# One-layer hybrid block: S5 state space, differential attention, gated feed-forward network

A Trainium2 kernel in Tile, and a series of changes to it. Each change is traced through the code, then its result is given.

The kernel normalizes 512 tokens of width 2048, projects them, runs an S5 scan branch and a differential attention branch, mixes both through gates and ends with a gated feed-forward network. Each weight block of `linear` is streamed by `wchunk` through the pool `wp`, split into a high and a low part, and multiplied by TensorE into four `lin` banks that ScalarE or VectorE empties. Attention works in two halves of four heads: `qk_prep` loads projections from the DRAM tile `qk`, normalizes and transposes them, and the row loop forms scores, softmax and output with the PSUM tags `S`, `T` and `O`. The large activations sit in the slabs of the pool `sl` and, after attention, also of `late`, and `at` and `aw` are open only during attention. The framework derives all semaphores from tile accesses, and a tile that reuses a slot waits for the release of the earlier one.

## The inputs

The reference program's inputs, by name, type and shape:

~~~text
x: float32 [1, 512, 2048]
norm1_w: float32 [1, 2048]
w_in: float32 [1, 2048, 8192]
lam_re: float32 [1, 64, 64]
lam_im: float32 [1, 64, 64]
log_step: float32 [1, 64]
ssm_b_re: float32 [1, 64, 64, 16]
ssm_b_im: float32 [1, 64, 64, 16]
ssm_c_re: float32 [1, 64, 16, 64]
ssm_c_im: float32 [1, 64, 16, 64]
ssm_d: float32 [1, 1024]
w_glu: float32 [1, 1024, 1024]
b_glu: float32 [1, 1024]
q_norm_w: float32 [1, 64]
k_norm_w: float32 [1, 64]
lambda_q1: float32 [1, 64]
lambda_k1: float32 [1, 64]
lambda_q2: float32 [1, 64]
lambda_k2: float32 [1, 64]
subln_w: float32 [1, 128]
w_proj_ssm: float32 [1, 1024, 2048]
w_proj_attn: float32 [1, 1024, 2048]
w_out: float32 [1, 2048, 2048]
rel_bias: float32 [32, 8]
norm2_w: float32 [1, 2048]
w_ffn_gate: float32 [1, 2048, 5632]
w_ffn_up: float32 [1, 2048, 5632]
w_ffn_down: float32 [1, 5632, 2048]
~~~

## The kernel

This version passes the check below.

~~~python
import math
from contextlib import ExitStack, contextmanager
import concourse.bass as bass
import concourse.tile as tile
from concourse import mybir
from concourse.masks import make_identity
F32 = mybir.dt.float32
F32R = mybir.dt.float32r
I32 = mybir.dt.int32
AF = mybir.ActivationFunctionType
ALU = mybir.AluOpType
AX = mybir.AxisListType
PSUM = bass.MemoryType.PSUM
DRAM = bass.MemoryType.DRAM
P = 128
T = 512
D = 2048
NT = T // P
KD = D // P
SW = 1024
AW = 1024
DFF = 5632
NH = 8
NREL = 639
LAMBDA_INIT = 0.8 - 0.6 * math.exp(-0.3 * 0)
CK = 2
class Block:
    def __init__(self, ctx, tc, a):
        self.ctx, self.tc, self.nc, self.a = ctx, tc, tc.nc, a
        self.bands = [0, 10_000_000, 20_000_000]
        tc.cur_priority = self.bands[1]
        pool = lambda name, bufs, **kw: ctx.enter_context(tc.tile_pool(name=name, bufs=bufs, **kw))
        self.cst = pool("cst", 1)
        self.wp = pool("wp", 2)
        self.sl = pool("sl", 1)
        self.wk = pool("wk", 5)
        self.ps = pool("ps", 1, space=PSUM)
        self.dr = pool("dr", 1, space=DRAM)
        self.n = 0
    @contextmanager
    def band(self, i):
        old = self.tc.cur_priority
        self.tc.cur_priority = self.bands[i]
        yield
        self.bands[i] = self.tc.cur_priority
        self.tc.cur_priority = old
    def uid(self, s):
        self.n += 1
        return f"{s}_{self.n}"
    def work(self, shape=(P, T), dt=F32):
        return self.wk.tile(list(shape), dt, tag="wk", name=self.uid("wk"))
    def bank(self, tag):
        return self.ps.tile([P, T], F32, tag=tag, bufs={"lin": 4, "S": 2}.get(tag, 1), name=self.uid(tag))
    def any_bank(self, k):
        return self.bank("SSTO"[k % 4])
    def slab(self, tag, shape, dt):
        return self.sl.tile(list(shape), dt, tag=tag, name=self.uid(tag))
    def constants(self):
        nc, a = self.nc, self.a
        self.ident = self.cst.tile([P, P], F32, name="ident")
        make_identity(nc, self.ident)
        self.mask = self.cst.tile([P, 4, 2, 16], F32, name="mask")
        nc.vector.memset(self.mask, 0.0)
        nc.vector.memset(self.mask[0:64, :, 0, :], 1.0)
        nc.vector.memset(self.mask[64:128, :, 1, :], 1.0)
        self.nmask = self.cst.tile([P, 4, 2, 16], F32, name="nmask")
        nc.vector.tensor_scalar(self.nmask, self.mask, -1.0, None, op0=ALU.mult)
        self.d_skip = self.cst.tile([P, SW // P], F32, name="d_skip")
        nc.gpsimd.dma_start(self.d_skip, a["ssm_d"][0].rearrange("(t p) -> p t", p=P))
    def rsqrt(self, pool, v, n):
        nc = self.nc
        f = pool.tile([P, n], F32, tag=f"rs_f{n}", name=self.uid("rs"))
        yi = pool.tile([P, n], I32, tag=f"rs_i{n}", name=self.uid("rs"))
        t = pool.tile([P, n], F32, tag=f"rs_t{n}", name=self.uid("rs"))
        nc.vector.tensor_copy(f, v.bitcast(I32))
        nc.vector.tensor_scalar(yi, f, -0.5, 1597463007.0, op0=ALU.mult, op1=ALU.add)
        y = yi.bitcast(F32)
        for _ in range(3):
            nc.vector.tensor_tensor(t, y, y, op=ALU.mult)
            nc.vector.tensor_tensor(t, t, v, op=ALU.mult)
            nc.vector.tensor_scalar(t, t, -0.5, 1.5, op0=ALU.mult, op1=ALU.add)
            nc.vector.tensor_tensor(y, y, t, op=ALU.mult)
        return y
    def exp(self, pool, x, n):
        nc = self.nc
        new = lambda dt=F32: pool.tile([P, n], dt, name=self.uid("ex"))
        ts = nc.vector.tensor_scalar
        tt = nc.vector.tensor_tensor
        xc, k, r, p, q = new(), new(), new(), new(), new()
        ts(xc, x, -150.0, 150.0, op0=ALU.max, op1=ALU.min)
        ts(k, xc, 1.4426950408889634, 12582912.0, op0=ALU.mult, op1=ALU.add)
        ts(k, k, -12582912.0, None, op0=ALU.add)
        ts(q, k, -0.693359375, None, op0=ALU.mult)
        tt(r, xc, q, op=ALU.add)
        ts(q, k, 2.12194440e-4, None, op0=ALU.mult)
        tt(r, r, q, op=ALU.add)
        ts(p, r, 1.9875691500e-4, 1.3981999507e-3, op0=ALU.mult, op1=ALU.add)
        for c in (8.3334519073e-3, 4.1665795894e-2, 1.6666665459e-1, 5.0000001201e-1):
            tt(p, p, r, op=ALU.mult)
            ts(p, p, c, None, op0=ALU.add)
        tt(q, r, r, op=ALU.mult)
        tt(p, p, q, op=ALU.mult)
        tt(p, p, r, op=ALU.add)
        ts(p, p, 1.0, None, op0=ALU.add)
        h = new()
        ts(h, k, 0.5, 12582912.0, op0=ALU.mult, op1=ALU.add)
        ts(h, h, -12582912.0, None, op0=ALU.add)
        tt(k, k, h, op=ALU.subtract)
        for e in (h, k):
            ei = new(I32)
            ts(ei, e, 127.0, 8388608.0, op0=ALU.add, op1=ALU.mult)
            tt(p, p, ei.bitcast(F32), op=ALU.mult)
        return p
    def sincos(self, pool, th, n):
        nc = self.nc
        new = lambda: pool.tile([P, n], F32, name=self.uid("sc"))
        ts = nc.vector.tensor_scalar
        tt = nc.vector.tensor_tensor
        k, kh, r, q, z, sp, cp = new(), new(), new(), new(), new(), new(), new()
        ts(k, th, 0.6366197723675814, 12582912.0, op0=ALU.mult, op1=ALU.add)
        ts(k, k, -12582912.0, None, op0=ALU.add)
        ts(kh, k, 1.0 / 4096, 12582912.0, op0=ALU.mult, op1=ALU.add)
        ts(kh, kh, -12582912.0, 4096.0, op0=ALU.add, op1=ALU.mult)
        kl = new()
        tt(kl, k, kh, op=ALU.subtract)
        first = True
        for part in (1.5703125, 4.837512969970703125e-4, 7.54978995489188216e-8):
            for kk in (kh, kl):
                ts(q, kk, -part, None, op0=ALU.mult)
                tt(r, th if first else r, q, op=ALU.add)
                first = False
        tt(z, r, r, op=ALU.mult)
        ts(sp, z, -1.9515295891e-4, 8.3321608736e-3, op0=ALU.mult, op1=ALU.add)
        tt(sp, sp, z, op=ALU.mult)
        ts(sp, sp, -1.6666654611e-1, None, op0=ALU.add)
        tt(sp, sp, z, op=ALU.mult)
        tt(sp, sp, r, op=ALU.mult)
        tt(sp, sp, r, op=ALU.add)
        ts(cp, z, 2.443315711809948e-5, -1.388731625493765e-3, op0=ALU.mult, op1=ALU.add)
        tt(cp, cp, z, op=ALU.mult)
        ts(cp, cp, 4.166664568298827e-2, None, op0=ALU.add)
        tt(cp, cp, z, op=ALU.mult)
        tt(cp, cp, z, op=ALU.mult)
        ts(q, z, -0.5, 1.0, op0=ALU.mult, op1=ALU.add)
        tt(cp, cp, q, op=ALU.add)
        f, f2, odd, even, sg = new(), new(), new(), new(), new()
        ts(q, k, 0.25, 12582912.0, op0=ALU.mult, op1=ALU.add)
        ts(q, q, -12582912.0, 4.0, op0=ALU.add, op1=ALU.mult)
        tt(f, k, q, op=ALU.subtract)
        tt(f2, f, f, op=ALU.mult)
        ts(odd, f2, 1.0, None, op0=ALU.is_equal)
        ts(even, odd, -1.0, 1.0, op0=ALU.mult, op1=ALU.add)
        s, c = new(), new()
        tt(s, sp, even, op=ALU.mult)
        tt(q, cp, odd, op=ALU.mult)
        tt(s, s, q, op=ALU.add)
        tt(c, cp, even, op=ALU.mult)
        tt(q, sp, odd, op=ALU.mult)
        tt(c, c, q, op=ALU.add)
        two = new()
        ts(two, f2, 4.0, None, op0=ALU.is_equal)
        for out, v in ((s, -1.0), (c, 1.0)):
            ts(sg, f, v, None, op0=ALU.is_equal)
            tt(sg, sg, two, op=ALU.add)
            ts(sg, sg, -2.0, 1.0, op0=ALU.mult, op1=ALU.add)
            tt(out, out, sg, op=ALU.mult)
        return s, c
    def s5_params(self):
        nc, a, tc = self.nc, self.a, self.tc
        NJ = 32
        keep = lambda name, shape=(P, NJ): self.cst.tile(list(shape), F32, name=name)
        ts, tt = nc.vector.tensor_scalar, nc.vector.tensor_tensor
        with tc.tile_pool(name="s5p", bufs=1) as pool:
            new = lambda: pool.tile([P, NJ], F32, name=self.uid("sp"))
            nat = pool.tile([NJ, 3, P], F32, name="s5nat")
            ls = pool.tile([NJ, 2], F32, name="s5ls")
            nc.gpsimd.dma_start(nat[:, 0, :], a["lam_re"][0].rearrange("(j g) p -> j (g p)", g=2))
            nc.gpsimd.dma_start(nat[:, 1, :], a["lam_im"][0].rearrange("(j g) p -> j (g p)", g=2))
            nc.gpsimd.dma_start(ls, a["log_step"][0].rearrange("(j g) -> j g", g=2))
            nc.vector.tensor_copy(
                nat[:, 2, :].rearrange("j (g p) -> j g p", g=2), ls.unsqueeze(2).broadcast_to([NJ, 2, 64]))
            tp = self.bank("T")
            for i in range(3):
                nc.tensor.transpose(tp[:, i * NJ:(i + 1) * NJ], nat[:, i, :], self.ident[:NJ, :NJ])
            lr, li, lst = new(), new(), new()
            ts(lr, tp[:, 0:NJ], -1e-4, None, op0=ALU.min)
            nc.vector.tensor_copy(li, tp[:, NJ:2 * NJ])
            nc.vector.tensor_copy(lst, tp[:, 2 * NJ:3 * NJ])
            dt = self.exp(pool, lst, NJ)
            x, th = new(), new()
            tt(x, lr, dt, op=ALU.mult)
            tt(th, li, dt, op=ALU.mult)
            e = self.exp(pool, x, NJ)
            s, c = self.sincos(pool, th, NJ)
            self.mag = keep("mag")
            nc.vector.tensor_copy(self.mag, e)
            nr, ni, den, q = new(), new(), new(), new()
            tt(nr, e, c, op=ALU.mult)
            ts(nr, nr, -1.0, None, op0=ALU.add)
            tt(ni, e, s, op=ALU.mult)
            tt(den, lr, lr, op=ALU.mult)
            tt(q, li, li, op=ALU.mult)
            tt(den, den, q, op=ALU.add)
            rden = new()
            nc.vector.reciprocal(rden, den)
            self.fr, self.fi = keep("fr"), keep("fi")
            tt(self.fr, nr, lr, op=ALU.mult)
            tt(q, ni, li, op=ALU.mult)
            tt(self.fr, self.fr, q, op=ALU.add)
            tt(self.fr, self.fr, rden, op=ALU.mult)
            tt(self.fi, ni, lr, op=ALU.mult)
            tt(q, nr, li, op=ALU.mult)
            tt(self.fi, self.fi, q, op=ALU.subtract)
            tt(self.fi, self.fi, rden, op=ALU.mult)
            self.c16, self.s16 = keep("c16", (P, NJ, 16)), keep("s16", (P, NJ, 16))
            nc.vector.memset(self.c16[:, :, 0:1], 1.0)
            nc.vector.memset(self.s16[:, :, 0:1], 0.0)
            tmp = pool.tile([P, NJ, 8], F32, name="s5tmp")
            self.pw = []
            for m in range(9):
                n = 1 << m
                if n < 16:
                    cb = c.unsqueeze(2).broadcast_to([P, NJ, n])
                    sb = s.unsqueeze(2).broadcast_to([P, NJ, n])
                    c0, s0 = self.c16[:, :, 0:n], self.s16[:, :, 0:n]
                    c1, s1, w = self.c16[:, :, n:2 * n], self.s16[:, :, n:2 * n], tmp[:, :, 0:n]
                    tt(c1, c0, cb, op=ALU.mult)
                    tt(w, s0, sb, op=ALU.mult)
                    tt(c1, c1, w, op=ALU.subtract)
                    tt(s1, s0, cb, op=ALU.mult)
                    tt(w, c0, sb, op=ALU.mult)
                    tt(s1, s1, w, op=ALU.add)
                else:
                    pc, ps, nps = keep(f"pc{m}"), keep(f"ps{m}"), keep(f"nps{m}")
                    nc.vector.tensor_copy(pc, c)
                    nc.vector.tensor_copy(ps, s)
                    ts(nps, s, -1.0, None, op0=ALU.mult)
                    self.pw.append((n, pc, ps, nps))
                if m < 8:
                    c2, s2, w2 = new(), new(), new()
                    tt(c2, c, c, op=ALU.mult)
                    tt(w2, s, s, op=ALU.mult)
                    tt(c2, c2, w2, op=ALU.subtract)
                    tt(s2, c, s, op=ALU.mult)
                    ts(s2, s2, 2.0, None, op0=ALU.mult)
                    tt(w2, c2, c2, op=ALU.mult)
                    w3 = new()
                    tt(w3, s2, s2, op=ALU.mult)
                    ts(w2, w2, -1.0, None, op0=ALU.add)
                    tt(w2, w2, w3, op=ALU.add)
                    ts(w2, w2, -0.5, None, op0=ALU.mult)
                    for v in (c2, s2):
                        tt(w3, v, w2, op=ALU.mult)
                        tt(v, v, w3, op=ALU.add)
                    c, s = c2, s2
    def s5_pools(self, stack):
        e = lambda name, bufs: stack.enter_context(self.tc.tile_pool(name=name, bufs=bufs))
        self.s5a = e("s5a", 1)
        self.s5w = e("s5w", 8)
        self.s5s = e("s5s", 8)
    def s5_weights(self, t):
        nc, a, pool = self.nc, self.a, self.s5a
        tt = nc.vector.tensor_tensor
        js = slice(4 * t, 4 * t + 4)
        br = pool.tile([P, 4, 16], F32, tag="br", name=self.uid("br"))
        bi = pool.tile([P, 4, 16], F32, tag="bi", name=self.uid("bi"))
        for dst, src in ((br, a["ssm_b_re"]), (bi, a["ssm_b_im"])):
            nc.gpsimd.dma_start(dst, src[0, 8 * t:8 * t + 8].rearrange("(j g) p c -> (g p) j c", g=2))
        fr = self.fr[:, js].unsqueeze(2).broadcast_to([P, 4, 16])
        fi = self.fi[:, js].unsqueeze(2).broadcast_to([P, 4, 16])
        bb = pool.tile([P, 2, 4, 16], F32, tag="bb", name=self.uid("bb"))
        q = pool.tile([P, 4, 16], F32, tag="bq", name=self.uid("bq"))
        tt(bb[:, 0], br, fr, op=ALU.mult)
        tt(q, bi, fi, op=ALU.mult)
        tt(bb[:, 0], bb[:, 0], q, op=ALU.subtract)
        tt(bb[:, 1], bi, fr, op=ALU.mult)
        tt(q, br, fi, op=ALU.mult)
        tt(bb[:, 1], bb[:, 1], q, op=ALU.add)
        bh = pool.tile([P, 2, 4, 16], F32R, tag="bh", name=self.uid("bh"))
        bl = pool.tile([P, 2, 4, 16], F32, tag="bl", name=self.uid("bl"))
        nc.vector.tensor_copy(bh, bb)
        tt(bl, bb, bh.bitcast(F32), op=ALU.subtract)
        blk = pool.tile([P, 4, 2, 4, 32], F32, tag="blk", name=self.uid("blk"))
        for ri in range(2):
            for r in range(4):
                src = bh.bitcast(F32) if r % 2 == 0 else bl
                tt(blk[:, :, ri, r, :].rearrange("p q (g c) -> p q g c", g=2),
                   src[:, ri].unsqueeze(2).broadcast_to([P, 4, 2, 16]), self.mask, op=ALU.mult)
        BT = pool.tile([P, 4, 2, P], F32R, tag="BT", bufs=2, name=self.uid("BT"))
        for h in range(2):
            tp = self.bank("T")
            for q in range(2):
                for ri in range(2):
                    nc.tensor.transpose(tp[:, (2 * q + ri) * P:(2 * q + ri + 1) * P],
                                        blk[:, 2 * h + q, ri].rearrange("p r c -> p (r c)"), self.ident)
            nc.scalar.activation(BT[:, 2 * h:2 * h + 2].rearrange("p q r s -> p (q r s)"), tp, AF.Copy)
        cn = pool.tile([P, 2, 2, 64], F32, tag="cn", name=self.uid("cn"))
        for ri, src in enumerate((a["ssm_c_re"], a["ssm_c_im"])):
            for d in range(2):
                nc.gpsimd.dma_start(cn[:, ri, d, :], src[0, 8 * t:8 * t + 8].rearrange("g c p -> (g c) p"))
        CT = pool.tile([P, 2, P], F32, tag="CT", bufs=2, name=self.uid("CT"))
        tp = self.bank("T")
        for ri in range(2):
            nc.tensor.transpose(tp[:, ri * P:(ri + 1) * P], cn[:, ri].rearrange("p d s -> p (d s)"), self.ident)
            tt(CT[:, ri].rearrange("p (q g c) -> p q g c", q=4, g=2),
               tp[:, ri * P:(ri + 1) * P].rearrange("p (q g c) -> p q g c", q=4, g=2),
               self.mask if ri == 0 else self.nmask, op=ALU.mult)
        return BT, CT
    def s5_table(self, j):
        nc = self.nc
        c = self.s5w.tile([P, T], F32, tag="s5w", name=self.uid("c"))
        s = self.s5w.tile([P, T], F32, tag="s5w", name=self.uid("s"))
        nc.scalar.activation(c[:, 0:16], self.c16[:, j, :], AF.Copy)
        nc.scalar.activation(s[:, 0:16], self.s16[:, j, :], AF.Copy)
        for n, pc, ps, nps in self.pw:
            lo, hi = slice(0, n), slice(n, 2 * n)
            nc.scalar.activation(c[:, hi], c[:, lo], AF.Copy, scale=pc[:, j:j + 1])
            nc.scalar.activation(s[:, hi], s[:, lo], AF.Copy, scale=pc[:, j:j + 1])
            nc.vector.scalar_tensor_tensor(c[:, hi], s[:, lo], nps[:, j:j + 1], c[:, hi], op0=ALU.mult, op1=ALU.add)
            nc.vector.scalar_tensor_tensor(s[:, hi], c[:, lo], ps[:, j:j + 1], s[:, hi], op0=ALU.mult, op1=ALU.add)
        return c, s
    def s5_tile(self, t, u):
        nc = self.nc
        tt = nc.vector.tensor_tensor
        BT, CT = self.s5_weights(t)
        uh = self.s5w.tile([P, T], F32R, tag="s5w", name=self.uid("uh"))
        ul = self.s5w.tile([P, T], F32R, tag="s5w", name=self.uid("ul"))
        nc.scalar.activation(uh, u, AF.Copy)
        tt(ul, u, uh.bitcast(F32), op=ALU.subtract)
        ust = self.s5a.tile([P, 4, T], F32R, tag="ust", name=self.uid("ust"))
        for q in range(4):
            for r in range(4):
                nc.gpsimd.dma_start(ust[32 * r:32 * r + 32, q, :], (uh if r < 2 else ul)[32 * q:32 * q + 32, :])
        new = lambda: self.s5w.tile([P, T], F32, tag="s5w", name=self.uid("t"))
        states = []
        for q in range(4):
            j = 4 * t + q
            c, s = self.s5_table(j)
            bu = []
            for ri in range(2):
                b = self.bank("S")
                nc.tensor.matmul(b, BT[:, q, ri, :], ust[:, q, :], start=True, stop=True)
                bu.append(b)
            mag = self.mag[:, j:j + 1].broadcast_to([P, T])
            t1, t2 = new(), new()
            tt(t1, c, bu[0], op=ALU.mult)
            tt(t2, s, bu[1], op=ALU.mult)
            tt(t1, t1, t2, op=ALU.add)
            nc.vector.tensor_tensor_scan(t1, mag, t1, 0.0, op0=ALU.mult, op1=ALU.add)
            t3, t4 = new(), new()
            tt(t3, c, bu[1], op=ALU.mult)
            tt(t4, s, bu[0], op=ALU.mult)
            tt(t3, t3, t4, op=ALU.subtract)
            nc.vector.tensor_tensor_scan(t3, mag, t3, 0.0, op0=ALU.mult, op1=ALU.add)
            sr = self.s5s.tile([P, T], F32, tag="s5s", name=self.uid("sr"))
            si = self.s5s.tile([P, T], F32, tag="s5s", name=self.uid("si"))
            tt(sr, c, t1, op=ALU.mult)
            tt(t2, s, t3, op=ALU.mult)
            tt(sr, sr, t2, op=ALU.subtract)
            tt(si, s, t1, op=ALU.mult)
            tt(t4, c, t3, op=ALU.mult)
            tt(si, si, t4, op=ALU.add)
            states.append((sr, si))
        y = self.bank("O")
        for ri in range(2):
            for q in range(4):
                nc.tensor.matmul(y[32 * q:32 * q + 32, :], CT[:, ri, 32 * q:32 * q + 32], states[q][ri],
                                 start=(ri == 0), stop=(ri == 1))
        nc.vector.scalar_tensor_tensor(u, u, self.d_skip[:, t:t + 1], y, op0=ALU.mult, op1=ALU.add)
    def wchunk(self, w, k0, c0):
        nc = self.nc
        with self.band(0):
            raw = self.wp.tile([P, CK, T], F32, tag="raw", bufs=3, name=self.uid("raw"))
            nc.sync.dma_start(raw, w[k0 * P:(k0 + CK) * P, c0:c0 + T].rearrange("(k p) c -> p k c", p=P))
            hi = self.wp.tile([P, CK, T], F32R, tag="whi", name=self.uid("whi"))
            lo = self.wp.tile([P, CK, T], F32R, tag="wlo", name=self.uid("wlo"))
            nc.scalar.activation(hi, raw, AF.Copy)
            nc.vector.tensor_tensor(lo, raw, hi.bitcast(F32), op=ALU.subtract)
        return hi, lo
    def linear(self, form, w, nk, c0, x, evac, k0=0):
        nc = self.nc
        acc = [self.bank("lin") for _ in range(4)]
        for kc in range(nk // CK):
            hi, lo = self.wchunk(w, k0 + kc * CK, c0)
            with self.band(2):
                for kk in range(CK):
                    k = kc * CK + kk
                    xh, xl = x(k)
                    for b in range(4):
                        bs = slice(b * P, (b + 1) * P)
                        if form == "A":
                            pairs = ((xh[:, bs], hi[:, kk, :]), (xh[:, bs], lo[:, kk, :]), (xl[:, bs], hi[:, kk, :]))
                        else:
                            pairs = ((hi[:, kk, bs], xh), (hi[:, kk, bs], xl), (lo[:, kk, bs], xh))
                        for i, (l, r) in enumerate(pairs):
                            nc.tensor.matmul(acc[b], l, r, start=(k == 0 and i == 0), stop=(k == nk - 1 and i == 2))
        for b in range(4):
            evac(b, acc[b])
    def split(self, hi, lo, x):
        self.nc.scalar.activation(hi, x, AF.Copy)
        self.nc.vector.tensor_tensor(lo, x, hi.bitcast(F32), op=ALU.subtract)
    def split_scaled(self, hi, lo, x, s):
        self.nc.scalar.activation(hi, x, AF.Copy, scale=s)
        self.nc.vector.scalar_tensor_tensor(lo, x, s, hi.bitcast(F32), op0=ALU.mult, op1=ALU.subtract)
    def column(self, name, src, n):
        t = self.cst.tile([P, n], F32, name=name)
        self.nc.gpsimd.dma_start(t, src.rearrange("(k p) -> p k", p=P))
        return t
    def norm1(self):
        nc, a = self.nc, self.a
        x = a["x"][0].rearrange("(i p) d -> i p d", p=P)
        xs = [self.slab(tag, (P, 2, D), F32) for tag in ("s5", "s7")]
        with self.band(0):
            for i in range(NT):
                nc.sync.dma_start(xs[i // 2][:, i % 2, :], x[i])
        w1 = self.column("norm1_w", a["norm1_w"][0], KD)
        self.hT = [(self.slab("s1", (P, 8, T), F32R), self.slab("s3", (P, 8, T), F32R)),
                   (self.slab("s2", (P, 8, T), F32R), self.slab("s4", (P, 8, T), F32R))]
        ss = self.cst.tile([P, NT, 4], F32, name="ss1")
        for i in range(NT):
            xi = xs[i // 2][:, i % 2, :]
            for c in range(4):
                nc.scalar.activation(self.work(), xi[:, c * T:(c + 1) * T], AF.Square, accum_out=ss[:, i, c:c + 1])
            v = self.cst.tile([P, 1], F32, name=f"v1_{i}")
            nc.vector.tensor_reduce(v, ss[:, i, :], op=ALU.add, axis=AX.X)
            nc.vector.tensor_scalar(v, v, 1.0 / D, 1e-6, op0=ALU.mult, op1=ALU.add)
            r = self.rsqrt(self.cst, v, 1)
            nc.vector.tensor_scalar(xi, xi, r, None, op0=ALU.mult)
        for k in range(KD):
            tp = self.any_bank(k)
            for i in range(NT):
                nc.tensor.transpose(tp[:, i * P:(i + 1) * P], xs[i // 2][:, i % 2, k * P:(k + 1) * P], self.ident)
            hi, lo = self.hT[k // 8]
            self.split_scaled(hi[:, k % 8, :], lo[:, k % 8, :], tp, w1[:, k:k + 1])
    def pair(self, parts):
        return lambda k: (parts[k // 8][0][:, k % 8, :], parts[k // 8][1][:, k % 8, :])
    def attn_consts(self):
        nc, a = self.nc, self.a
        c = lambda name, shape: self.cst.tile(list(shape), F32, name=name)
        self.qw, self.kw, self.sw = c("qw", (P, 1)), c("kw", (P, 1)), c("sw", (P, 1))
        for dst, src in ((self.qw, a["q_norm_w"]), (self.kw, a["k_norm_w"])):
            for h in range(2):
                nc.gpsimd.dma_start(dst[64 * h:64 * h + 64, :], src[0].rearrange("(p o) -> p o", o=1))
        nc.gpsimd.dma_start(self.sw, a["subln_w"][0].rearrange("(p o) -> p o", o=1))
        nc.vector.tensor_scalar(self.qw, self.qw, 0.125, None, op0=ALU.mult)
        nc.vector.tensor_scalar(self.sw, self.sw, 1.0 - LAMBDA_INIT, None, op0=ALU.mult)
        self.nlam = c("nlam", (P, 1))
        self.strip = self.dr.tile([NH, P, 640], F32, name="strip")
        with self.tc.tile_pool(name="ac", bufs=1) as pool:
            lam = pool.tile([P, 4, 64], F32, name="lam4")
            for i, n in enumerate(("lambda_q1", "lambda_k1", "lambda_q2", "lambda_k2")):
                nc.gpsimd.dma_start(lam[:, i, :], a[n][0:1, :].broadcast_to([P, 64]))
            pr = pool.tile([P, 2, 64], F32, name="lampr")
            l4 = lam.rearrange("p (m q) d -> p m q d", q=2)
            nc.vector.tensor_tensor(pr, l4[:, :, 0, :], l4[:, :, 1, :], op=ALU.mult)
            sm = pool.tile([P, 2], F32, name="lamsm")
            nc.vector.tensor_reduce(sm, pr, op=ALU.add, axis=AX.X)
            e = self.exp(pool, sm, 2)
            nc.vector.tensor_tensor(self.nlam, e[:, 1:2], e[:, 0:1], op=ALU.subtract)
            nc.vector.tensor_scalar(self.nlam, self.nlam, -LAMBDA_INIT, None, op0=ALU.add)
            oh = pool.tile([32, 640], F32, name="onehot")
            rb = pool.tile([32, NH], F32, name="relb")
            nc.gpsimd.dma_start(oh, a["onehot"])
            nc.gpsimd.dma_start(rb, a["rel_bias"])
            row = pool.tile([NH, 640], F32, name="row")
            for c0 in (0, 320):
                tp = self.bank("O")
                nc.tensor.matmul(tp[:NH, :320], rb, oh[:, c0:c0 + 320], start=True, stop=True)
                nc.vector.tensor_copy(row[:, c0:c0 + 320], tp[:NH, :320])
            one = self.dr.tile([NH, 640], F32, name="strip_row")
            nc.gpsimd.dma_start(one, row)
            nc.gpsimd.dma_start(self.strip, one.unsqueeze(1).broadcast_to([NH, P, 640]))
    def attn_pools(self, stack):
        e = lambda name, bufs: stack.enter_context(self.tc.tile_pool(name=name, bufs=bufs))
        self.at = e("at", 2)
        self.aw = e("aw", 6)
    def awork(self, shape=(P, T)):
        return self.aw.tile(list(shape), F32, tag="aw", name=self.uid("aw"))
    def bias_tile(self, h):
        nc = self.nc
        t = self.at.tile([P, T], F32, tag="bias", bufs=4, name=self.uid("bias"))
        s = self.strip[h]
        nc.gpsimd.dma_start(t, bass.AP(tensor=s.tensor, offset=s.offset + 127, ap=[[639, P], [1, T]]))
        nc.vector.memset(t[0:64, 448:512], -1e30)
        return t
    def qk_prep(self, src, w):
        nc = self.nc
        out = self.at.tile([P, 4, T], F32, tag="qk", bufs=4, name=self.uid("qk"))
        v = self.at.tile([P, NT * 8], F32, tag="v8", name=self.uid("v8"))
        grp = lambda t: t.rearrange("p (g d) -> p g d", d=64)
        zs = []
        for i in range(NT):
            z = self.at.tile([P, T], F32, tag="z", bufs=4, name=self.uid("z"))
            nc.gpsimd.dma_start(z, src[:, i, :])
            sq = self.awork()
            nc.scalar.activation(sq, z, AF.Square)
            nc.vector.tensor_reduce(v[:, 8 * i:8 * i + 8], grp(sq), op=ALU.add, axis=AX.X)
            zs.append(z)
        nc.vector.tensor_scalar(v, v, 1.0 / 64, 1e-6, op0=ALU.mult, op1=ALU.add)
        r = self.rsqrt(self.at, v, NT * 8)
        for i, z in enumerate(zs):
            nc.vector.tensor_tensor(grp(z), grp(z), r[:, 8 * i:8 * i + 8].unsqueeze(2).broadcast_to([P, 8, 64]), op=ALU.mult)
            tp = self.bank("T")
            for h in range(4):
                nc.tensor.transpose(tp[:, h * P:(h + 1) * P], z[:, h * P:(h + 1) * P], self.ident)
            nc.scalar.activation(out[:, :, i * P:(i + 1) * P], tp.rearrange("p (h t) -> p h t", h=4), AF.Copy, scale=w)
        return out
    def attention(self, half, qk, v, oT):
        nc = self.nc
        small = lambda n: self.at.tile([P, n], F32, tag=f"a{n}", bufs=8, name=self.uid("as"))
        bias = [self.bias_tile(4 * half + h) for h in range(4)]
        qT, kT = self.qk_prep(qk[half], self.qw), self.qk_prep(qk[2 + half], self.kw)
        for i in range(NT):
            W = P * (i + 1)
            op = self.bank("O")
            for h in range(4):
                s, mx, z = [], small(2), small(2)
                sp = [self.bank("S")[:, :W] for _ in range(2)]
                for m in range(2):
                    ms = slice(64 * m, 64 * m + 64)
                    nc.tensor.matmul(sp[m], qT[ms, h, i * P:(i + 1) * P], kT[ms, h, 0:W], start=True, stop=True)
                for m in range(2):
                    sb = self.awork()[:, :W]
                    nc.vector.tensor_tensor_reduce(sb, sp[m], bias[h][:, T - W:T], 1.0, -3.0e38,
                                                   op0=ALU.add, op1=ALU.max, accum_out=mx[:, m:m + 1])
                    s.append(sb)
                nc.vector.tensor_scalar(mx, mx, -1.0, None, op0=ALU.mult)
                for m in range(2):
                    nc.scalar.activation(s[m], s[m], AF.Exp, bias=mx[:, m:m + 1], accum_out=z[:, m:m + 1])
                rz = small(2)
                nc.vector.reciprocal(rz, z)
                nc.vector.tensor_tensor(rz[:, 1:2], rz[:, 1:2], self.nlam, op=ALU.mult)
                nc.vector.tensor_scalar(s[0], s[0], rz[:, 0:1], None, op0=ALU.mult)
                nc.vector.scalar_tensor_tensor(s[0], s[1], rz[:, 1:2], s[0], op0=ALU.mult, op1=ALU.add)
                tp = self.bank("T")
                for kt in range(i + 1):
                    nc.tensor.transpose(tp[:, kt * P:(kt + 1) * P], s[0][:, kt * P:(kt + 1) * P], self.ident)
                pT = s[1]
                nc.scalar.activation(pT, tp[:, :W], AF.Copy)
                for kt in range(i + 1):
                    nc.tensor.matmul(op[:, h * P:(h + 1) * P], pT[:, kt * P:(kt + 1) * P],
                                     v[:, kt, (4 * half + h) * P:(4 * half + h + 1) * P], start=(kt == 0), stop=(kt == i))
            o, sq = self.awork(), self.awork()
            nc.scalar.activation(o, op, AF.Copy)
            nc.scalar.activation(sq, o, AF.Square)
            vv = small(4)
            nc.vector.tensor_reduce(vv, sq.rearrange("p (h d) -> p h d", h=4), op=ALU.add, axis=AX.X)
            nc.vector.tensor_scalar(vv, vv, 1.0 / P, 1e-5, op0=ALU.mult, op1=ALU.add)
            r = self.rsqrt(self.at, vv, 4)
            nc.vector.tensor_tensor(o.rearrange("p (h d) -> p h d", h=4), o.rearrange("p (h d) -> p h d", h=4),
                                    r.unsqueeze(2).broadcast_to([P, 4, P]), op=ALU.mult)
            tp = self.bank("T")
            for h in range(4):
                nc.tensor.transpose(tp[:, h * P:(h + 1) * P], o[:, h * P:(h + 1) * P], self.ident)
            nc.scalar.activation(sq, tp, AF.Copy, scale=self.sw)
            nc.gpsimd.dma_start(oT[4 * half:4 * half + 4, :, i * P:(i + 1) * P].rearrange("h e t -> e h t"),
                                sq.rearrange("p (h t) -> p h t", h=4))
    def build(self, out):
        nc, a, tc = self.nc, self.a, self.tc
        self.constants()
        self.norm1()
        self.s5_params()
        self.attn_consts()
        bglu = self.column("b_glu", a["b_glu"][0], SW // P)
        w2 = self.column("norm2_w", a["norm2_w"][0], KD)
        w_in = a["w_in"][0]
        hx = self.pair(self.hT)
        y = self.slab("s5", (P, 8, T), F32)
        def u_evac(cg):
            def evac(b, ps):
                with self.band(0):
                    nc.scalar.activation(y[:, 4 * cg + b, :], ps, AF.Copy)
            return evac
        for cg in range(2):
            self.linear("B", w_in, KD, cg * T, hx, u_evac(cg))
        r1 = ExitStack()
        self.s5_pools(r1)
        for t in range(8):
            self.s5_tile(t, y[:, t, :])
        r1.close()
        gates = self.dr.tile([32, P, T], F32, name="gates")
        def gate_evac(cg):
            def evac(b, ps):
                g = self.work()
                with self.band(0):
                    nc.scalar.activation(g, ps, AF.Sigmoid)
                nc.gpsimd.dma_start(gates[4 * cg + b], g)
            return evac
        for cg in range(8):
            self.linear("B", w_in, KD, 4096 + cg * T, hx, gate_evac(cg))
        v = self.slab("s7", (P, NT, AW), F32)
        def v_evac(cg):
            def evac(b, ps):
                with self.band(0):
                    nc.scalar.activation(v[:, b, cg * T:(cg + 1) * T], ps, AF.Copy)
            return evac
        for cg in range(2):
            self.linear("A", w_in, KD, 3072 + cg * T, hx, v_evac(cg))
        qk = self.dr.tile([4, P, NT, T], F32, name="qk")
        def qk_evac(idx):
            def evac(i, ps):
                z = self.work()
                with self.band(0):
                    nc.scalar.activation(z, ps, AF.Copy)
                nc.gpsimd.dma_start(qk[idx, :, i, :], z)
            return evac
        for idx in (0, 2, 1, 3):
            self.linear("A", w_in, KD, 1024 + idx * T, hx, qk_evac(idx))
        for t in range(8):
            nc.scalar.activation(y[:, t, :], y[:, t, :], AF.Gelu_apprx_tanh)
        r2 = ExitStack()
        self.attn_pools(r2)
        oT = self.dr.tile([NH, P, T], F32, name="oT")
        for half in range(2):
            self.attention(half, qk, v, oT)
        r2.close()
        yh, yl = self.slab("s1", (P, 8, T), F32R), self.slab("s3", (P, 8, T), F32R)
        for t in range(8):
            with self.band(0):
                self.split(yh[:, t, :], yl[:, t, :], y[:, t, :])
        gh, gl = self.slab("s2", (P, 8, T), F32R), self.slab("s4", (P, 8, T), F32R)
        def glu_evac(cg):
            def evac(b, ps):
                t = 4 * cg + b
                g = self.work()
                with self.band(0):
                    nc.scalar.activation(g, ps, AF.Sigmoid, bias=bglu[:, t:t + 1])
                    nc.vector.tensor_tensor(g, g, y[:, t, :], op=ALU.mult)
                    self.split(gh[:, t, :], gl[:, t, :], g)
            return evac
        for cg in range(2):
            self.linear("B", a["w_glu"][0], 8, cg * T, self.pair([(yh, yl)]), glu_evac(cg))
        ms = [self.slab("s1", (P, 8, T), F32), self.slab("s3", (P, 8, T), F32)]
        def gate(idx):
            g = self.work()
            nc.gpsimd.dma_start(g, gates[idx])
            return g
        def ssm_evac(cg):
            g = [gate(4 * cg + b) for b in range(4)]
            def evac(b, ps):
                t = 4 * cg + b
                with self.band(0):
                    nc.vector.tensor_tensor(ms[t // 8][:, t % 8, :], ps, g[b], op=ALU.mult)
            return evac
        for cg in range(4):
            self.linear("B", a["w_proj_ssm"][0], 8, cg * T, self.pair([(gh, gl)]), ssm_evac(cg))
        late = self.ctx.enter_context(tc.tile_pool(name="late", bufs=1))
        def lslab(tag, shape, dt):
            return late.tile(list(shape), dt, tag=tag, name=self.uid(tag))
        of = self.slab("s5", (P, NH, T), F32)
        for h in range(NH):
            nc.gpsimd.dma_start(of[:, h, :], oT[h])
        oh, ol = self.slab("s7", (P, NH, T), F32R), lslab("s6", (P, NH, T), F32R)
        for h in range(NH):
            self.split(oh[:, h, :], ol[:, h, :], of[:, h, :])
        m = [(self.slab("s2", (P, 8, T), F32R), self.slab("s4", (P, 8, T), F32R)),
             (lslab("s8", (P, 8, T), F32R), lslab("s9", (P, 8, T), F32R))]
        def attn_evac(cg):
            g = [gate(16 + 4 * cg + b) for b in range(4)]
            def evac(b, ps):
                t = 4 * cg + b
                with self.band(0):
                    nc.vector.tensor_tensor(g[b], ps, g[b], op=ALU.mult)
                    nc.vector.tensor_tensor(g[b], g[b], ms[t // 8][:, t % 8, :], op=ALU.add)
                    self.split(m[t // 8][0][:, t % 8, :], m[t // 8][1][:, t % 8, :], g[b])
            return evac
        for cg in range(4):
            self.linear("B", a["w_proj_attn"][0], 8, cg * T, self.pair([(oh, ol)]), attn_evac(cg))
        x2 = [self.slab("s5", (P, NT, 1024), F32), self.slab("s1", (P, NT, 1024), F32)]
        xv = a["x"][0].rearrange("(i p) d -> p i d", p=P)
        for s in range(2):
            nc.sync.dma_start(x2[s], xv[:, :, s * 1024:(s + 1) * 1024])
        x2s = lambda cg, i: x2[cg // 2][:, i, (cg % 2) * T:(cg % 2 + 1) * T]
        ss = self.cst.tile([P, NT, 4], F32, name="ss2")
        h2 = [(self.slab("s7", (P, 8, T), F32R), lslab("s6", (P, 8, T), F32R)),
              (self.slab("s3", (P, 8, T), F32R), self.slab("s2", (P, 8, T), F32R))]
        def out_evac(cg):
            def evac(i, ps):
                with self.band(0):
                    nc.vector.tensor_tensor(x2s(cg, i), x2s(cg, i), ps, op=ALU.add)
                nc.scalar.activation(self.work(), x2s(cg, i), AF.Square, accum_out=ss[:, i, cg:cg + 1])
            return evac
        for cg in range(4):
            self.linear("A", a["w_out"][0], KD, cg * T, self.pair(m), out_evac(cg))
            for kk in range(4):
                k = 4 * cg + kk
                tp = self.any_bank(k)
                for i in range(NT):
                    nc.tensor.transpose(tp[:, i * P:(i + 1) * P], x2s(cg, i)[:, kk * P:(kk + 1) * P], self.ident)
                self.split_scaled(h2[k // 8][0][:, k % 8, :], h2[k // 8][1][:, k % 8, :], tp, w2[:, k:k + 1])
        v2 = self.cst.tile([P, NT], F32, name="v2")
        nc.vector.tensor_reduce(v2, ss, op=ALU.add, axis=AX.X)
        nc.vector.tensor_scalar(v2, v2, 1.0 / D, 1e-6, op0=ALU.mult, op1=ALU.add)
        r2 = self.rsqrt(self.cst, v2, NT)
        ones = self.cst.tile([P, P], F32, name="ones")
        nc.vector.memset(ones, 1.0)
        R = self.cst.tile([P, T], F32, name="R")
        tp = self.bank("O")
        for i in range(NT):
            dg = self.work((P, P))
            nc.vector.tensor_scalar(dg, self.ident, r2[:, i:i + 1], None, op0=ALU.mult)
            nc.tensor.matmul(tp[:, i * P:(i + 1) * P], ones, dg, start=True, stop=True)
        nc.vector.tensor_copy(R, tp)
        h2x = self.pair(h2)
        ncg = DFF // T
        ov = out[0].rearrange("(i p) d -> i p d", p=P)
        for c0 in range(0, ncg, 2):
            cgs = range(c0, min(c0 + 2, ncg))
            last = c0 + 2 >= ncg
            act = (self.slab("s4", (P, 8, T), F32R), lslab("s8", (P, 8, T), F32R))
            for cg in cgs:
                sg4 = lslab("s9", (P, 4, T), F32)
                sg = [sg4[:, b, :] for b in range(4)]
                def g_evac(b, ps):
                    with self.band(0):
                        nc.vector.tensor_tensor(sg[b], ps, R, op=ALU.mult)
                    nc.scalar.activation(sg[b], sg[b], AF.Silu)
                def u_evac(b, ps):
                    t = 4 * (cg - c0) + b
                    u = self.work()
                    with self.band(0):
                        nc.vector.tensor_tensor(u, ps, R, op=ALU.mult)
                    nc.vector.tensor_tensor(u, u, sg[b], op=ALU.mult)
                    self.split(act[0][:, t, :], act[1][:, t, :], u)
                self.linear("B", a["w_ffn_gate"][0], KD, cg * T, h2x, g_evac)
                self.linear("B", a["w_ffn_up"][0], KD, cg * T, h2x, u_evac)
            for oc in range(4):
                def d_evac(i, ps):
                    with self.band(0):
                        nc.vector.tensor_tensor(x2s(oc, i), x2s(oc, i), ps, op=ALU.add)
                    if last:
                        nc.sync.dma_start(ov[i, :, oc * T:(oc + 1) * T], x2s(oc, i))
                self.linear("A", a["w_ffn_down"][0], 4 * len(cgs), oc * T, self.pair([act]), d_evac, k0=4 * c0)
_INS = ["x", "norm1_w", "w_in", "lam_re", "lam_im", "log_step", "ssm_b_re", "ssm_b_im", "ssm_c_re", "ssm_c_im",
        "ssm_d", "w_glu", "b_glu", "q_norm_w", "k_norm_w", "lambda_q1", "lambda_k1", "lambda_q2", "lambda_k2",
        "subln_w", "w_proj_ssm", "w_proj_attn", "w_out", "rel_bias", "norm2_w", "w_ffn_gate", "w_ffn_up",
        "w_ffn_down"]
def _onehot(np):
    starts = [0, 1, 2, 3, 4, 5, 6, 7, 8, 12, 16, 23, 32, 46, 64, 91]
    m = np.zeros((32, 640), np.float32)
    for r in range(NREL):
        rel = r - 511
        b = max(i for i, s in enumerate(starts) if s <= abs(rel))
        m[b + (16 if rel > 0 else 0), r] = 1.0
    return m
def kernel(**inputs):
    import numpy as _np
    import concourse.bacc as _bacc
    from concourse.bass_utils import run_bass_kernel_spmd as _run
    nc = _bacc.Bacc("TRN2", target_bir_lowering=False, num_devices=1)
    arrays, aps = {}, {}
    for name in _INS + ["onehot"]:
        arr = _onehot(_np) if name == "onehot" else _np.ascontiguousarray(inputs[name])
        arrays[f"in_{name}_dram"] = arr
        aps[name] = nc.dram_tensor(f"in_{name}_dram", arr.shape, mybir.dt.from_np(arr.dtype), kind="ExternalInput").ap()
    out = nc.dram_tensor("out_0_dram", (1, T, D), F32, kind="ExternalOutput").ap()
    with tile.TileContext(nc, schedule_with_timeline_sim=True) as tc:
        with ExitStack() as ctx:
            Block(ctx, tc, aps).build(out)
    r = _run(nc, [arrays], core_ids=[0])
    return r.results[0]["out_0_dram"]
~~~

## The check

Each version is built for the chip and then run in the instruction-level simulator with its race detector on. The run must end, and the outputs must be finite and agree with the reference within bounds. A version can fail by a data race (a PSUM bank conflict among them), a semaphore race, a deadlock, NaN or inf, wrong values, a read of memory that it has not written, or a refusal by the build. The simulator fills memory that was never written with NaN and refuses most reads of bytes that still belong to an earlier tile. Tile gives a tile its slot at its first write; tiles of one tag take their slots in the order in which the code first writes them, while other ready work may be reordered; a deadlock over slots is found when the kernel is built.

## Change 1, to the kernel above

~~~diff
--- before.py
+++ after.py
@@ -473,7 +473,7 @@
     def attn_pools(self, stack):
         e = lambda name, bufs: stack.enter_context(self.tc.tile_pool(name=name, bufs=bufs))
         self.at = e("at", 2)
-        self.aw = e("aw", 6)
+        self.aw = e("aw", 10)
     def awork(self, shape=(P, T)):
         return self.aw.tile(list(shape), F32, tag="aw", name=self.uid("aw"))
     def bias_tile(self, h):
@@ -490,7 +490,7 @@
         grp = lambda t: t.rearrange("p (g d) -> p g d", d=64)
         zs = []
         for i in range(NT):
-            z = self.at.tile([P, T], F32, tag="z", bufs=4, name=self.uid("z"))
+            z = self.awork()
             nc.gpsimd.dma_start(z, src[:, i, :])
             sq = self.awork()
             nc.scalar.activation(sq, z, AF.Square)
@@ -505,12 +505,15 @@
                 nc.tensor.transpose(tp[:, h * P:(h + 1) * P], z[:, h * P:(h + 1) * P], self.ident)
             nc.scalar.activation(out[:, :, i * P:(i + 1) * P], tp.rearrange("p (h t) -> p h t", h=4), AF.Copy, scale=w)
         return out
-    def attention(self, half, qk, v, oT):
+    def attention(self, half, pre, qk, v, oT):
         nc = self.nc
         small = lambda n: self.at.tile([P, n], F32, tag=f"a{n}", bufs=8, name=self.uid("as"))
         bias = [self.bias_tile(4 * half + h) for h in range(4)]
-        qT, kT = self.qk_prep(qk[half], self.qw), self.qk_prep(qk[2 + half], self.kw)
+        qT, kT = pre
+        nxt = None
         for i in range(NT):
+            if half == 0 and i == 2:
+                nxt = (self.qk_prep(qk[1], self.qw), self.qk_prep(qk[3], self.kw))
             W = P * (i + 1)
             op = self.bank("O")
             for h in range(4):
@@ -555,6 +558,7 @@
             nc.scalar.activation(sq, tp, AF.Copy, scale=self.sw)
             nc.gpsimd.dma_start(oT[4 * half:4 * half + 4, :, i * P:(i + 1) * P].rearrange("h e t -> e h t"),
                                 sq.rearrange("p (h t) -> p h t", h=4))
+        return nxt
     def build(self, out):
         nc, a, tc = self.nc, self.a, self.tc
         self.constants()
@@ -611,8 +615,9 @@
         r2 = ExitStack()
         self.attn_pools(r2)
         oT = self.dr.tile([NH, P, T], F32, name="oT")
+        pre = (self.qk_prep(qk[0], self.qw), self.qk_prep(qk[2], self.kw))
         for half in range(2):
-            self.attention(half, qk, v, oT)
+            pre = self.attention(half, pre, qk, v, oT)
         r2.close()
         yh, yl = self.slab("s1", (P, 8, T), F32R), self.slab("s3", (P, 8, T), F32R)
         for t in range(8):
~~~

The change prepares the second half's `qT` and `kT` inside the first half's loop at `i == 2`, moves `z` from its own tag into `aw`, and raises `aw` from 6 to 10 buffers. Two things are to be checked: whether the four `qk` slots hold both halves' pairs for as long as each is read, and whether ten `aw` slots cover every `z`, `sq` and score tile live at once.

The pool `at` is opened once and both halves run inside it. The tag `qk` has `bufs=4` and is requested four times: for `qk[0]` and `qk[2]` in `build`, then for `qk[1]` and `qk[3]` when `half == 0 and i == 2`. Four tiles take four slots, so no slot is written twice, and the first pair stays readable for rows 2 and 3. `return nxt` hands the second pair to `half` 1, and `for idx in (0, 2, 1, 3)` has written all four DRAM sources.

In one `qk_prep`, each `sq` ends at its `tensor_reduce`, while each `z` lives until its transposes. The peak is four `z` and one `sq`, five tiles. The call at `i == 2` stands between two rows, where every earlier `s`, `o` and `sq` has had its last reader, and a head holds two score tiles. Every tile's last reader is thus traced before the tenth request after it. Space is even as well: `at` gives up 4 × 2 KiB and `aw` gains 4 × 2 KiB.

Verdict: it passes the check.

Result: the version passed the check.

## Change 2, on top of change 1

~~~diff
--- before.py
+++ after.py
@@ -608,7 +608,7 @@
                     nc.scalar.activation(z, ps, AF.Copy)
                 nc.gpsimd.dma_start(qk[idx, :, i, :], z)
             return evac
-        for idx in (0, 2, 1, 3):
+        for idx in (0, 2):
             self.linear("A", w_in, KD, 1024 + idx * T, hx, qk_evac(idx))
         for t in range(8):
             nc.scalar.activation(y[:, t, :], y[:, t, :], AF.Gelu_apprx_tanh)
~~~

The change shortens the loop of query and key projections in `build` from indices 0, 2, 1, 3 to indices 0 and 2. Two things are to be checked: whether every slice of the DRAM tile `qk` that `qk_prep` loads is written earlier in the kernel, and whether the `lin` and `wk` tiles still pass in order from these projections to their next users.

The DRAM tile `qk` is [4, P, NT, T], sixteen slices of [128, 512]. Its only writer is `nc.gpsimd.dma_start(qk[idx, :, i, :], z)` in `qk_evac`, which covers four slices for each `idx`. With `for idx in (0, 2)` the writer reaches `qk[0]` and `qk[2]`, eight slices. The readers are unchanged from the version it starts from: `build` prepares `qk[0]` and `qk[2]`, and `attention` at `half == 0 and i == 2` calls `self.qk_prep(qk[1], self.qw)` and `self.qk_prep(qk[3], self.kw)`. Their `nc.gpsimd.dma_start(z, src[:, i, :])` loads eight slices that no line has written. The first is `qk[1, :, 0, :]`, since `z` tiles of the tag `aw` are first written in code order. Unwritten memory holds NaN, so that whole source slice is NaN.

The other place is in order. Each `linear` takes four `lin` banks and empties all four in `evac`, and each `wk` tile is released by its store into `qk`. Two fewer calls leave the `w_glu` projection with free banks and tiles. The missing writes decide.

Verdict: it produces NaN or inf.

Result: the version produced NaN or inf.

~~~text
NonfiniteError: qk_6026 has 65536 nan elements, 100%
~~~

## Change 3, to the kernel above

~~~diff
--- before.py
+++ after.py
@@ -515,7 +515,11 @@
             op = self.bank("O")
             for h in range(4):
                 s, mx, z = [], small(2), small(2)
-                sp = [self.bank("S")[:, :W] for _ in range(2)]
+                if W <= 256:
+                    b = self.bank("S")
+                    sp = [b[:, 0:W], b[:, 256:256 + W]]
+                else:
+                    sp = [self.bank("S")[:, :W] for _ in range(2)]
                 for m in range(2):
                     ms = slice(64 * m, 64 * m + 64)
                     nc.tensor.matmul(sp[m], qT[ms, h, i * P:(i + 1) * P], kT[ms, h, 0:W], start=True, stop=True)
~~~

The change places both score maps of a head in one `S` bank, at columns 0 and 256, when `W` is at most 256. Two things are to be checked: whether the second matmul's `start=True` leaves the first map's scores in that bank intact, and whether each `tensor_tensor_reduce` reads its half of the bank only when no matmul is writing there.

In one head, `m = 0` writes `b[:, 0:W]` and `m = 1` writes `b[:, 256:256 + W]`, each by one matmul that starts and stops its own sum. The start flag clears written-bits of the bank, not data, and nothing is added to the first map later, so its scores stay. Both matmuls are traced before the first `tensor_tensor_reduce`, VectorE's reads of the bank are ordered behind PE's writes, and the next writer of the slot needs the release after both reads. Both places hold.

The two writers remain. `ms` takes partitions 0 to 63 for `m = 0` and 64 to 127 for `m = 1`, so the stationary operands lie in different row tiles. Already at `i == 0`, with `W` = 128, both write one bank over all 128 partitions. They are traced one after the other on PE, neither reads the other's output, and no wait separates them. The page "PSUM — Partial Sum Buffer" of the Trainium skill says that different row tiles cannot write one bank at once and that software must synchronize them. These collide, on the chip too.

Verdict: it fails with a data race.

Result: the version failed with a data race.

~~~text
PsumBankConflict: PSUM bank conflict (core 0): PE WRITE(S_1131_7217) and the earlier PE WRITE(S_1131_7217) both use PSUM bank 0, partitions 0-31, and nothing orders them: the earlier instruction is PE instruction #3136 and engine PE is only synchronized with PE instructions through #3125. PSUM collision: two Tensor Engine matmuls from different row tiles (stationary operands at SBUF partitions 0 and 64, tiling mode 64x128) write the same PSUM bank quadrant (partitions 0-127 and 0-127) without ordering. The PE array runs different row tiles of one tiling mode concurrently; on trn2 this is NRT error 1004 (PSUM_COLLISION) at 4 or more fp32 columns per matmul and silently wrong sums at 1-2 columns. Order the two with a semaphore wait, or put them on different banks. (neuron-cc's scheduler fences such pairs, in a pass concourse does not run; Tile serializes the accesses to each PSUM bank.)
[cut]
~~~
